# A change to a kernel

A Trainium2 kernel in Tile. Each change is traced through the code before it is run; then its result is given, and at the end why.

## The inputs

From the reference program:

~~~python
D_MODEL = 1024
BATCH = 1
SEQ = 1024
DEPTH = 1
DEC_BATCH = 8
DEC_SEQ = 4
PAST_LEN = 2048
PAGE_SIZE = 128
D_MIX = D_MODEL
N_ATTN_HEADS = 8
HEAD_DIM = 64
ATTN_WIDTH = N_ATTN_HEADS * HEAD_DIM
CONV_CH = D_MIX - ATTN_WIDTH
CONV_W = 3
D_FF = 2816
D_PROJ = 3 * ATTN_WIDTH + N_ATTN_HEADS + 3 * CONV_CH
Q_BLOCK = 128
EPS = 1e-6
FORGET_BIAS_LO = 2.0
FORGET_BIAS_HI = 10.0
kernel_name = 'hymba_fox_shortconv_macaron_step'
_drawn_inputs = setup_inputs
def setup_inputs(seed: int = 0) -> dict:
    key = jax.random.key(seed)
    ks = jax.random.split(key, 24)
    n_pages = PAST_LEN // PAGE_SIZE
    n_used = DEC_BATCH * n_pages
    n_pool = n_used + n_used // 4
    f32 = jnp.float32
    def nrm(k, shape, scale):
        return jax.random.normal(k, shape, f32) * scale
    def gain(k, n):
        return 1.0 + 0.02 * jax.random.normal(k, (DEPTH, n), f32)
    head_bias = jnp.linspace(FORGET_BIAS_LO, FORGET_BIAS_HI, N_ATTN_HEADS, dtype=f32)
    page_table = jax.random.permutation(ks[0], n_pool)[:n_used].reshape(DEC_BATCH, n_pages).astype(jnp.int32)
    return {
        'x_prompt': nrm(ks[1], (BATCH, SEQ, D_MODEL), 1.0),
        'x_sample': nrm(ks[2], (DEC_BATCH, DEC_SEQ, D_MODEL), 1.0),
        'cache_k': nrm(ks[3], (DEPTH, n_pool, PAGE_SIZE, N_ATTN_HEADS, HEAD_DIM), 1.0),
        'cache_v': nrm(ks[4], (DEPTH, n_pool, PAGE_SIZE, N_ATTN_HEADS, HEAD_DIM), 1.0),
        'cache_logf': jax.nn.log_sigmoid(head_bias + jax.random.normal(ks[5], (DEPTH, n_pool, PAGE_SIZE, N_ATTN_HEADS), f32)),
        'state_conv': nrm(ks[6], (DEPTH, DEC_BATCH, CONV_W - 1, CONV_CH), 1.0),
        'page_table': page_table,
        'g_ffn1': gain(ks[7], D_MODEL),
        'w1_ffn1': nrm(ks[8], (DEPTH, D_MODEL, D_FF), D_MODEL ** -0.5),
        'w3_ffn1': nrm(ks[9], (DEPTH, D_MODEL, D_FF), D_MODEL ** -0.5),
        'w2_ffn1': nrm(ks[10], (DEPTH, D_FF, D_MODEL), D_FF ** -0.5),
        'g_mix': gain(ks[11], D_MODEL),
        'w_in': nrm(ks[12], (DEPTH, D_MODEL, D_PROJ), D_MODEL ** -0.5),
        'b_f': head_bias + 0.3 * jax.random.normal(ks[13], (DEPTH, N_ATTN_HEADS), f32),
        'conv_w': nrm(ks[14], (DEPTH, CONV_W, CONV_CH), CONV_W ** -0.5),
        'g_attn_out': gain(ks[15], ATTN_WIDTH),
        'g_conv_out': gain(ks[16], CONV_CH),
        'w_out': nrm(ks[17], (DEPTH, D_MIX, D_MODEL), D_MIX ** -0.5),
        'g_ffn2': gain(ks[18], D_MODEL),
        'w1_ffn2': nrm(ks[19], (DEPTH, D_MODEL, D_FF), D_MODEL ** -0.5),
        'w3_ffn2': nrm(ks[20], (DEPTH, D_MODEL, D_FF), D_MODEL ** -0.5),
        'w2_ffn2': nrm(ks[21], (DEPTH, D_FF, D_MODEL), D_FF ** -0.5),
        'g_final': 1.0 + 0.02 * jax.random.normal(ks[22], (D_MODEL,), f32),
    }
def setup_inputs(seed=0):
    import zlib
    import numpy as np
    out = dict(_drawn_inputs(seed))
    spreads = {}
    factors = {'g_ffn1': 4.656, 'g_attn_out': 5.795, 'g_conv_out': 5.691, 'g_ffn2': 8.0, 'g_final': 2.822}
    for name, (base, spread) in spreads.items():
        noise = np.random.default_rng([zlib.crc32(name.encode()), seed]).standard_normal(out[name].shape)
        drawn = base * np.exp(spread * noise) if base else spread * noise
        out[name] = __import__('jax').numpy.asarray(drawn.astype(out[name].dtype))
    for name, factor in factors.items():
        out[name] = (out[name] * factor).astype(out[name].dtype)
    return out
~~~

## The kernel

This version passes the check below. Parts that the changes do not touch are left out, as marked.

~~~python
import math
from contextlib import ExitStack, nullcontext
import concourse.bass as bass
import concourse.tile as tile
from concourse import mybir
from concourse._compat import with_exitstack
F32 = mybir.dt.float32
F32R = mybir.dt.float32r
BF16 = mybir.dt.bfloat16
I32 = mybir.dt.int32
AF = mybir.ActivationFunctionType
ALU = mybir.AluOpType
AX = mybir.AxisListType
PSUM = bass.MemoryType.PSUM
DRAM = bass.MemoryType.DRAM
P = 128
D = 1024
KD = 8
FF = 2816
NF = FF // P
SEQ = 1024
NS = 32
NB = 8
NT = 4
H = 8
HD = 64
NHP = 4
TOK = SEQ + NS
CH = 264
NCH = 4
MC = 352
NMC = 3
PAGES = 16
PAST = PAGES * P
# ... lines 35 to 45 left out
C_BD = 256
C_SELQ = 768
C_MASKN = 776
C_ONEH = 840
C_SELH = 904
C_N = 1032
G_F1, G_MIX, G_F2, G_FIN, G_AT, G_CO, CW = 0, 8, 16, 24, 32, 36, 40
PRM_N = 52
class Step:
# ... lines 55 to 57 left out
        self.io = ios
        self.after = None
        self.turn = 0
        self.nrs = 2
    def load(self, src, n):
        raw = self.wp.tile([P, n], F32, tag="wraw", bufs=3, name="wraw")
# ... lines 64 to 66 left out
    def split(self, x, n):
        nc = self.nc
        self.turn = (self.turn + 1) % 8
        wp = self.wps[self.turn * len(self.wps) // 8]
        wh = wp.tile([P, n], F32R, tag="wh", bufs=4, name="wh")
        nc.scalar.copy(wh, x)
        wl = wp.tile([P, n], F32R, tag="wl", bufs=4, name="wl")
        nc.vector.tensor_sub(wl, x, wh)
        return wh, wl
    def weight(self, src, n, m=P):
        raw = self.load(src, n)
# ... lines 78 to 85 left out
        nc.tensor.matmul(ps, w[0], x[0], start=start, stop=False)
        nc.tensor.matmul(ps, w[0], x[1], start=False, stop=False)
        nc.tensor.matmul(ps, w[1], x[0], start=False, stop=stop)
    def dot(self, ps, ws, xs, start=True, stop=True):
# ... lines 90 to 93 left out
        return self.ps.tile([P, 512], F32, tag="g", bufs=8, name="ps")[:, :n]
# ... lines 95 to 109 left out
        nc.tensor.matmul(ps, self.ones_r, ah, start=True, stop=False)
        nc.tensor.matmul(ps, self.ones_r, al, start=False, stop=True)
# ... lines 112 to 135 left out
        nc.tensor.matmul(ps, self.ones_r, ah, start=True, stop=False)
        nc.tensor.matmul(ps, self.ones_r, al, start=False, stop=True)
# ... lines 138 to 140 left out
        nc.scalar.activation(rs, ps, AF.Sqrt, bias=self.eps, scale=1.0 / n)
        nc.vector.reciprocal(rs, rs)
        return rs
    def norm(self, ts, col, n, ps=None, short=True, then=None):
        ps = self.bank() if ps is None else ps
# ... lines 146 to 150 left out
        for i, t in enumerate(ts):
            for k in range(4):
                c = col + 4 * i + k
                self.scale(t[:, k, :], t[:, k, :], self.prm[:, c:c + 1], rs)
                if then and k % 2:
                    then(i, k - 1)
    def scale(self, t, x, g, rs):
        self.nc.vector.scalar_tensor_tensor(t, x, g, rs, ALU.mult, ALU.mult)
    def parts(self, hi, lo, x):
        self.nc.scalar.copy(hi, x)
        self.nc.vector.tensor_sub(lo, x, hi)
    def op_tile(self, i):
        return self.opp[i].tile([P, 4, CH], F32R, tag=f"op{i}", bufs=1, name=f"op{i}")
    def op_parts(self, pair, blk, x):
        hi, lo = self.op_tile(14 * pair + 2 * blk), self.op_tile(14 * pair + 2 * blk + 1)
        self.parts(hi, lo, x)
        return [(hi[:, k, :], lo[:, k, :]) for k in range(4)]
    def halves(self, pair, half, top, bot, ops):
        if half == 0:
# ... lines 170 to 175 left out
    def plain_part(self, tiles, ops):
        hi, lo = tiles
        self.parts(hi, lo, self.x1[0])
        ops["B12"] = [(hi[:, k, :], lo[:, k, :]) for k in range(4)]
# ... lines 180 to 193 left out
    def wtiles(self, name, x, w):
        wh, wl = self.split(x, 512)
        w[name] = [(wh[:, i:i + P], wl[:, i:i + P]) for i in range(0, 512, P)]
    def small(self, tag, bufs=2):
        return self.tmp.tile([P, CH], F32, tag=tag, bufs=bufs, name=tag)
    def plain(self, w1, w3, fs, p, ops, h_d, between=None):
        nc = self.nc
        ws = []
        for n, f in enumerate(fs):
# ... lines 203 to 207 left out
            ws.append(w)
            if n == 0 and between:
                between()
        for half in range(2):
            b = (("B11", "B21"), ("B12", "B22"))[half]
            for f, w in zip(fs, ws):
                pg, pu = self.bank(), self.bank()
                self.dot(pg, w["A11"] + w["A12"], ops[b[0]] + ops[b[1]])
                s = self.small(f"s{half}")
# ... lines 217 to 220 left out
                nc.gpsimd.dma_start(h_d[2 * p + half][:, f, :], t)
    def blocked(self, w1, w3, f, pairs, ops, h_d):
# ... lines 223 to 245 left out
        for n, p in order:
# ... lines 247 to 251 left out
            if n == 0:
                z["m1"] = small("m1")
                nc.scalar.copy(z["m1"], ps)
            elif n == 1:
                z["s0"] = small("s0")
                nc.vector.tensor_add(z["s0"], ps, z["m1"])
                nc.scalar.activation(z["s0"], z["s0"], AF.Silu)
# ... lines 259 to 261 left out
            elif n == 3:
                z["m5"] = small("m5")
                nc.scalar.copy(z["m5"], ps)
# ... lines 265 to 275 left out
            else:
                t = small("t")
                nc.vector.tensor_add(t, ps, z["u2"])
                nc.vector.tensor_mul(t, t, z["s0"])
# ... lines 280 to 286 left out
    def down(self, w2, h_d, hp, x_of, done, sections, hb, ends=False):
        nc = self.nc
        xs, accs, sums, sqs, late = {}, {}, {}, {}, []
        def final(c):
            if c in sums:
                nc.tensor.matmul(sums[c], self.ones, sqs[c], start=False, stop=True)
# ... lines 293 to 297 left out
        before = {}
        for n, (cs, f0, f1) in enumerate(sections):
# ... lines 300 to 311 left out
            for c in cs:
                hs[c] = []
                for f in range(f0, f1, 2):
                    u = used % hb
                    p, b = (hp[0], n0) if u < n0 else (hp[1], hb - n0)
                    h = p.tile([P, 2, 2, CH], F32R, tag="h", bufs=b, name="h")
                    used += 1
                    raw = h[:, 1].bitcast(F32)
# ... lines 320 to 322 left out
                    with self.tc.issue_after(tie) if tie else nullcontext():
                        ins[c] = nc.sync.dma_start(raw, h_d[c][:, f:f + 2, :]).ins
                    j += 1
                    self.parts(h[:, 0], h[:, 1], raw)
                    hs[c] += [(h[:, 0, i, :], h[:, 1, i, :]) for i in range(2)]
            live = j
            for d in range(KD):
                if d:
                    self.after = ins[cs[0]] if d < 2 else None
# ... lines 332 to 335 left out
                for c in cs:
# ... lines 337 to 339 left out
                    if late and d % 4 == 0 and c == cs[-1]:
# ... lines 341 to 346 left out
                    nc.vector.scalar_tensor_tensor(x, o, 0.5, x, ALU.mult, ALU.add)
                    if f1 < NF:
                        continue
                    if ends and end:
                        if d == 0:
                            sums[c] = self.bank()
                        else:
                            nc.tensor.matmul(sums[c], self.ones, sqs[c], start=d == 1, stop=False)
# ... lines 355 to 360 left out
                    if d == KD - 1:
                        late.append(c)
        for c in late:
            final(c)
@with_exitstack
def kernel_body(ctx: ExitStack, tc: tile.TileContext, io: dict):
    nc = tc.nc
    K = Step(tc, io)
    cp = ctx.enter_context(tc.tile_pool(name="cp", bufs=1, side="left"))
    K.wp = ctx.enter_context(tc.tile_pool(name="wp", bufs=1, side="left"))
    es_w = ExitStack()
    dp = ctx.enter_context(tc.tile_pool(name="dp", bufs=1, space=DRAM))
    def pool(es, name, side="right", **kw):
        return es.enter_context(tc.tile_pool(name=name, bufs=1, side=side, reuse_waits="tile", **kw))
    cst = cp.tile([P, C_N], F32, name="cst")
    prm = K.prm = cp.tile([P, PRM_N], F32, name="prm")
    bf = cp.tile([H, 1], F32, name="bf")
    ones = K.ones = cp.tile([P, P], F32, name="ones")
    K.ones_r = cp.tile([P, P], F32R, name="ones_r")
    K.eps = cp.tile([P, 1], F32, name="eps")
# ... lines 381 to 389 stand in the diff
    h2_d = [dp.tile([P, NF, CH], F32, name=f"h2_d{c}") for c in range(NCH)]
    qk_d = {(kind, t): [dp.tile([P, SEQ], F32, name=f"{kind}{j}_d{t}") for j in range(2)]
            for kind in "qk" for t in range(NHP)}
    v_d = [dp.tile([P, SEQ], F32, name=f"v_d{t}") for t in range(NHP)]
    co_d = [dp.tile([P, TOK], F32, name=f"co_d{t}") for t in range(4)]
    at_d = [dp.tile([P, TOK], F32, name=f"at_d{t}") for t in range(NHP)]
    qx_d = dp.tile([H, 4, SEQ], F32, name="qx_d")
    kx_d = dp.tile([H, 4, SEQ], F32, name="kx_d")
    K.wps = [K.wp, pool(es_w, "wp2", "left")]
    es_ps = ExitStack()
    K.ps = pool(es_ps, "ps1", space=PSUM)
    es_l, es_r = ExitStack(), ExitStack()
    K.opp = [pool(es_l, "op_l", "left")] * 14 + [pool(es_r, "op_r")] * 14
    K.tmp = pool(es_r, "t1")
    xp = pool(es_r, "x1")
    ops = [{}, {}]
    def first(c):
        ts = [xp.tile([P, 4, CH], F32, tag="x", bufs=4, name="x") for _ in range(2)]
        for i, t in enumerate(ts):
            if c == 0:
                for d in (0, 2):
                    nc.sync.dma_start(t[:, d:d + 2, :], io["xT"][c, :, 4 * i + d:4 * i + d + 2, :])
            else:
                nc.sync.dma_start(t, io["xT"][c, :, 4 * i:4 * i + 4, :])
        if c == 0:
            nc.gpsimd.dma_start(prm, io["prm"])
            nc.vector.memset(ones, 1.0)
            nc.vector.memset(K.eps, EPS)
            nc.scalar.activation(K.small("m5"), K.eps.broadcast_to([P, CH]), AF.Sqrt)
            nc.scalar.copy(K.ones_r, ones)
        if c == 0:
            hl = [[K.op_tile(2 * i + j) for j in range(2)] for i in range(2)]
            def then(i, k):
                K.parts(*(t[:, k:k + 2] for t in hl[i]), ts[i][:, k:k + 2])
            K.norm(ts, G_F1, D, short=False, then=then)
            K.x0 = ts
            for (hi, lo), name in zip(hl, ("B11", "B21")):
                ops[0][name] = [(hi[:, k, :], lo[:, k, :]) for k in range(4)]
            return
        K.norm(ts, G_F1, D, short=c < 2)
        K.halves(c // 2, c % 2, *ts, ops[c // 2])
    def second():
        first(1)
        K.plain_part([K.op_tile(24), K.op_tile(25)], ops[0])
    w1, w3 = io["w1a"], io["w3a"]
    first(0)
    K.plain(w1, w3, (0, 1), 0, ops[0], h1_d, second)
    K.blocks(0, ops[0])
    K.plain(w1, w3, (2,), 0, ops[0], h1_d)
    first(2)
    K.plain(w1, w3, (3,), 0, ops[0], h1_d)
    K.plain(w1, w3, (4,), 0, ops[0], h1_d)
    first(3)
    K.plain(w1, w3, (5,), 0, ops[0], h1_d)
# ... lines 444 to 449 stand in the diff
    es_l.close()
    es_r.close()
    es_x = ExitStack()
    xpool = pool(es_x, "xh", "right")
    XH = xpool.tile([P, KD, TOK], F32R, name="XH")
    XL = xpool.tile([P, KD, TOK], F32R, name="XL")
    with ExitStack() as es:
        hp = [pool(es, "h1", "left"), pool(es, "h1b", "left")]
        xp = pool(es, "x2")
        K.tmp = pool(es, "t2")
        def x_in(c):
            x = xp.tile([P, KD, CH], F32, tag="x", bufs=2, name="x")
            nc.sync.dma_start(x, io["xT"][c])
            return x
        def done1(c, x, ps):
            nc.gpsimd.dma_start(x_d[c], x)
            rs = K.rstd(ps, D)
            cs = slice(c * CH, (c + 1) * CH)
            for k0 in range(0, KD, 4):
                for d in range(k0, k0 + 4):
                    K.scale(x[:, d, :], x[:, d, :], gain(G_MIX, d), rs)
                K.parts(XH[:, k0:k0 + 4, cs], XL[:, k0:k0 + 4, cs], x[:, k0:k0 + 4, :])
        K.nrs = 1
        K.down(io["w2a"], h1_d, hp, x_in, done1, DOWN1, 16, False)
    es_ps.close()
    es_w.close()
    K.wps = [K.wp]
    with ExitStack() as es:
        smp = pool(es, "smp", "left")
        mix = pool(es, "mix", "left")
        pg = es.enter_context(tc.tile_pool(name="pg", bufs=3, space=PSUM, reuse_waits="tile"))
        psc = es.enter_context(tc.tile_pool(name="psc", bufs=2, space=PSUM, reuse_waits="tile"))
        ppv = es.enter_context(tc.tile_pool(name="ppv", bufs=1, space=PSUM, reuse_waits="tile"))
        ptr = es.enter_context(tc.tile_pool(name="ptr", bufs=2, space=PSUM, reuse_waits="tile"))
        pt = mix.tile([P, NB * PAGES], I32, name="pt")
        nc.sync.dma_start(pt, io["pt"].rearrange("b s -> (b s)").rearrange("(o n) -> o n", o=1)
                          .broadcast_to([P, NB * PAGES]))
        ptl = mix.tile([P, 2, PAGES], I32, name="ptl")
        for b in range(NB):
            nc.sync.dma_start(ptl[32 * (b % 4):32 * (b % 4) + 32, b // 4, :],
                              io["pt"][b:b + 1, :].broadcast_to([32, PAGES]))
        cin = mix.tile([P, 2], I32, name="cin")
        nc.sync.dma_start(cin, io["cin"])
# ... lines 493 to 513 stand in the diff
            K.dot(ps, ws, [(XH[:, k, cs], XL[:, k, cs]) for k in range(KD)])
            return ps
        def cols(c):
            return slice(c * MC, min((c + 1) * MC, SEQ)), min(MC, SEQ - c * MC)
        def proj(i, kind, t):
            ws = K.weight(io["w_in"][i], D)
            for c in range(NMC):
                ps = win(ws, c)
                cs, n = cols(c)
                hi = mix.tile([P, MC], F32R, tag="cg", bufs=3, name="zh")
                lo = mix.tile([P, MC], F32R, tag="zl", bufs=2, name="zl")
                if kind == "q":
                    nc.scalar.activation(hi, ps, AF.Copy, scale=0.125)
                    nc.vector.scalar_tensor_tensor(lo, ps, 0.125, hi, ALU.mult, ALU.subtract)
# ... lines 528 to 537 stand in the diff
                    nc.scalar.copy(hi, st)
                    nc.vector.tensor_sub(lo, st, hi)
                    nc.sync.dma_start(io["ko"][t, :, c * MC:(c + 1) * MC], st)
                    if c == NMC - 1:
                        nc.vector.tensor_copy(KS[:, t, :], st[:, n:MC])
                for dst, z in zip(qk_d[kind, t], (hi, lo)):
                    nc.sync.dma_start(dst[:, cs], z[:, :n].bitcast(F32))
                yield
        ext = mix.tile([P, 2, 2, NS], F32, name="ext")
        cq = mix.tile([P, 2], F32, name="cq")
        bN = mix.tile([P, 2, NS], F32, name="bN")
        def forget(other):
            raw = K.load(io["w_fl"], KD * H).rearrange("p (k h) -> p k h", h=H)
            wf = K.wp.tile([P, 512], F32R, tag="wh", bufs=4, name="wf")[:, :KD * (32 + H)]
            nc.vector.memset(wf.bitcast(F32), 0.0)
            wf = wf.rearrange("p (k m) -> p k m", k=KD)
            nc.scalar.copy(wf[:, :, :H], raw)
            nc.vector.tensor_sub(wf[:, :, 32:], raw, wf[:, :, :H])
            z = mix.tile([P, TOK], F32, tag="U", bufs=1, name="z")
            for c in range(NMC):
                if c == NMC - 1:
                    other()
                ps = pg.tile([P, 512], F32, tag="pg", name="pg")[:, :MC]
                cs = slice(c * MC, (c + 1) * MC)
                for k in range(KD):
                    for j, X in enumerate((XH, XL)):
                        nc.tensor.matmul(ps[:32 + H], wf[:, k, :], X[:, k, cs], start=k + j == 0,
                                         stop=k + j == KD)
                nc.scalar.activation(z[:H, cs], ps[:H], AF.Identity, bias=bf)
                nc.vector.tensor_add(z[:H, cs], ps[32:32 + H], z[:H, cs])
            zt = mix.tile([P, 9, H], F32, name="zt")
            nc.gpsimd.memset(zt, 0.0)
            pz = ptr.tile([P, 512], F32, tag="tr", name="pz")
            pzv = pz[:, 0:72].rearrange("p (j h) -> p j h", h=H)
            for j in range(9):
                n = min(P, TOK - j * P)
                nc.tensor.transpose(pzv[:n, j, :], z[:H, j * P:j * P + n], ident[:H, :H])
            nc.vector.tensor_copy(zt[:, 0:8, :], pzv[:, 0:8, :])
            nc.vector.tensor_copy(zt[:NS, 8, :], pzv[:NS, 8, :])
            zf = zt.rearrange("p j h -> p (j h)")
            e = mix.tile([P, 72], F32, name="e")
            s2 = mix.tile([P, 72], F32, name="s2")
            pl = mix.tile([P, 72], F32, name="pl")
            lf = mix.tile([P, 9, H], F32, name="lf")
            nc.scalar.activation(e, zf, AF.Abs)
            nc.scalar.activation(e, e, AF.Exp, scale=-1.0)
            nc.vector.tensor_scalar(s2, e, 2.0, None, ALU.add)
# ... lines 585 to 587 left out
            nc.vector.tensor_scalar(pl, s2, 1.0 / 19, None, ALU.mult)
            for n in range(17, 2, -2):
                nc.vector.scalar_tensor_tensor(pl, pl, 1.0 / n, s2, ALU.add, ALU.mult)
            nc.vector.scalar_tensor_tensor(pl, pl, 1.0, e, ALU.add, ALU.mult)
            nc.vector.tensor_scalar(zf, zf, 0.0, None, ALU.min)
            nc.vector.scalar_tensor_tensor(lf.rearrange("p j h -> p (j h)"), pl, -2.0, zf,
                                           ALU.mult, ALU.add)
            nc.sync.dma_start(io["fo"][0:SEQ, :].rearrange("(j p) h -> p j h", p=P), lf[:, 0:8, :])
            nc.sync.dma_start(io["fo"][SEQ:TOK, :], lf[:NS, 8, :])
            LF = mix.tile([P, TOK], F32, tag="U", bufs=1, name="LF")
            for j0 in range(0, 9, 4):
                pl2 = ptr.tile([P, 512], F32, tag="tr", name="pl2")
                w = 0
                for j in range(j0, min(j0 + 4, 9)):
                    n = min(P, TOK - j * P)
                    nc.tensor.transpose(pl2[:H, w:w + n], lf[:n, j, :], ident[:n, :n])
                    w += n
                nc.scalar.copy(LF[:H, j0 * P:j0 * P + w], pl2[:H, :w])
            T1 = smp.tile([P, PAST + P], F32, tag="S", bufs=1, name="T1")
            T2 = smp.tile([P, PAST + P], F32, tag="B", bufs=1, name="T2")
            C, CHI = T1[:H, 0:SEQ], T1[:H, SEQ:2 * SEQ]
            CLO, CN = T2[:H, 0:SEQ], T2[:H, SEQ:2 * SEQ]
            nc.vector.memset(CN, 1.0)
            nc.vector.tensor_tensor_scan(C, CN, LF[:H, 0:SEQ], zero[:H], ALU.mult, ALU.add)
            for r in range(2):
                nc.sync.dma_start(qx_d[:, r, :], CN)
                nc.sync.dma_start(kx_d[:, 2 + r, :], CN)
            nc.scalar.copy(CHI.bitcast(F32R), C)
            nc.vector.tensor_sub(CLO.bitcast(F32R), C, CHI)
            nc.sync.dma_start(qx_d[:, 2, :], CHI)
            nc.sync.dma_start(qx_d[:, 3, :], CLO)
            nc.vector.tensor_scalar(C, CHI, -1.0, None, ALU.mult)
            nc.vector.tensor_scalar(CN, CLO, -1.0, None, ALU.mult)
            nc.sync.dma_start(kx_d[:, 0, :], C)
            nc.sync.dma_start(kx_d[:, 1, :], CN)
            cn = mix.tile([P, NB, NT], F32, name="cn")
            LS = LF[:H, SEQ:TOK].rearrange("h (b t) -> h b t", t=NT)
# ... lines 625 to 639 stand in the diff
        qs = [proj(t, "q", t) for t in range(NHP)]
        forget(lambda: next(qs[0]))
        for g in qs:
            for _ in g:
# ... lines 644 to 660 stand in the diff
                        raw[:, s, :], src[bass.ds(page, 1)].rearrange("o p c -> p (o c)")))
# ... lines 662 to 688 stand in the diff
            for i in range(4):
                R = smp.tile([P, 4, P], F32, tag="R", bufs=4, name="R")
                for s in range(4):
# ... lines 692 to 794 stand in the diff
                cw = [prm[:, CW + 4 * i + t:CW + 4 * i + t + 1] for i in range(3)]
                U = mix.tile([P, TOK], F32, tag="U", bufs=1, name="U")
                E_ = mix.tile([P, NB, 2 + NT], F32, tag="E", bufs=2, name="E")
                nc.vector.memset(U[:, 0:2], 0.0)
                nc.sync.dma_start(E_[:, :, 0:2], io["state"][t])
                ws = K.weight(io["w_in"][16 + t], D)
                cg = []
                for c in range(NMC):
                    ps = win(ws, c)
                    g_ = mix.tile([P, MC], F32, tag="cg", bufs=3, name="cg")
                    nc.scalar.copy(g_, ps)
                    cg.append(g_)
                    yield
                ws = K.weight(io["w_in"][20 + t], D)
                for c in range(NMC):
                    ps = win(ws, c)
                    cs, n = cols(c)
                    nc.vector.tensor_mul(U[:, 2 + cs.start:2 + cs.stop], ps[:, :n], cg[c][:, :n])
                    if n < MC:
                        nc.vector.tensor_mul(E_[:, :, 2:], ps[:, n:].rearrange("p (b t) -> p b t", t=NT),
                                             cg[c][:, n:].rearrange("p (b t) -> p b t", t=NT))
                    yield
                q.dma_start(io["cpo"][t], U[:, SEQ:SEQ + 2])
                q.dma_start(io["cso"][t], E_[:, :, NT:])
                ys = []
                for c in range(NMC):
                    cs, n = cols(c)
                    y = mix.tile([P, MC], F32, tag="cg", bufs=3, name="y")
                    src = [U[:, i + cs.start:i + cs.stop] for i in range(3)]
                    nc.scalar.activation(y[:, :n], src[0], AF.Copy, scale=cw[0])
                    for i in (1, 2):
                        nc.vector.scalar_tensor_tensor(y[:, :n], src[i], cw[i], y[:, :n], ALU.mult, ALU.add)
                    if n < MC:
                        ye = y[:, n:].rearrange("p (b t) -> p b t", t=NT)
                        nc.scalar.activation(ye, E_[:, :, 0:NT], AF.Copy, scale=cw[0])
                        for i in (1, 2):
                            nc.vector.scalar_tensor_tensor(ye, E_[:, :, i:i + NT], cw[i], ye,
                                                           ALU.mult, ALU.add)
                    ys.append(y)
                ws = K.weight(io["w_in"][12 + t], D)
                for c in range(NMC):
                    ps = win(ws, c)
                    st = mix.tile([P, MC], F32, tag="st", bufs=3, name="st")
                    nc.vector.tensor_mul(st, ps, ys[c])
                    q.dma_start(co_d[t][:, c * MC:(c + 1) * MC], st)
                    yield
        def values():
            for t in range(NHP):
                ws = K.weight(io["w_in"][8 + t], D)
                for c in range(NMC):
                    ps = win(ws, c)
                    cs, n = cols(c)
                    st = mix.tile([P, MC], F32, tag="st", bufs=3, name="st")
                    nc.scalar.copy(st, ps)
                    nc.sync.dma_start(v_d[t][:, cs], st[:, :n])
                    nc.sync.dma_start(io["vo"][t, :, c * MC:(c + 1) * MC], st)
                    if n < MC:
                        nc.vector.tensor_copy(VT[:, t, :], st[:, n:MC])
                    yield
            vnew()
        def chain(*gs):
            for g_ in gs:
                yield from g_
        A = chain(sample(0), sample(1))
        due = 0.0
        for work, rate in ((chain(*(proj(NHP + t, "k", t) for t in range(NHP))), RK),
                           (values(), RV), (conv(), RC)):
            for _ in work:
                due += rate
                while due >= 1:
# ... lines 865 to 869 left out
    for t in range(NHP):
        nc.gpsimd.dma_start(at_d[t][:, SEQ:TOK], atS[:, t, :])
# ... lines 872 to 874 left out
    with ExitStack() as es:
        ap_ = pool(es, "ap", "left")
        ptr = pool(es, "ptr2", space=PSUM)
        ppv = pool(es, "ppv2", space=PSUM)
        pss = pool(es, "pss", space=PSUM)
        RX = HD + 4
        K.tmp = ap_
        def conv_norm(c, co, ps=None):
            cs = slice(c * CH, (c + 1) * CH)
            for t in range(4):
                nc.sync.dma_start(co[:, t, :], co_d[t][:, cs])
            K.norm([co], G_CO, 512, ps, short=c < 3)
            hi, lo = (opc.tile([P, 4, CH], F32R, tag=f"op{14 + 4 * c + j}", bufs=1, name="opc")
                      for j in range(2))
            K.parts(hi, lo, co)
            xo[c] = [(hi[:, k, :], lo[:, k, :]) for k in range(4)]
        def load_v(hp):
            vt = ap_.tile([P, SEQ], F32, tag="vt", bufs=1, name="vt")
            nc.sync.dma_start(vt, v_d[hp])
            V = ap_.tile([P, 8, 2, HD], F32R, tag="V", bufs=2, name="V")
            VF = ap_.tile([P, 8, HD], F32, tag="VF", bufs=2, name="VF")
            for j0 in range(0, 8, 4):
                pt_ = ptr.tile([P, 512], F32, tag="tr", bufs=2, name="ptv")
                for j in range(4):
                    nc.tensor.transpose(pt_[:, j * P:(j + 1) * P],
                                        vt[:, (j0 + j) * P:(j0 + j + 1) * P], ident)
                pv_ = pt_.rearrange("p (j a d) -> p j a d", j=4, a=2)
                nc.scalar.copy(V[:, j0:j0 + 4, 0, :], pv_[:, :, 0, :])
                nc.vector.tensor_sub(V[:, j0:j0 + 4, 1, :], pv_[:, :, 0, :], V[:, j0:j0 + 4, 0, :])
                nc.scalar.copy(VF[:, j0:j0 + 4, :], pv_[:, :, 1, :])
            return V, VF
        def load_qk(h):
            hp, pr = h // 2, slice(HD * (h % 2), HD * (h % 2) + HD)
            KA, KB, QA, QB = (ap_.tile([P, SEQ], F32R, tag=n, bufs=2, name=n)
                              for n in ("KA", "KB", "QA", "QB"))
            (qh, ql), (kh, kl) = qk_d["q", hp], qk_d["k", hp]
            for dst, src in ((KA[:HD], kh[pr, :]), (KA[HD:], kh[pr, :]),
                             (QA[:HD], qh[pr, :]), (QA[HD:], ql[pr, :]),
                             (KB[:HD], kl[pr, :]), (KB[HD:RX], kx_d[h]),
                             (QB[:HD], qh[pr, :]), (QB[HD:RX], qx_d[h])):
                ins = nc.sync.dma_start(dst.bitcast(F32), src)
# ... lines 916 to 918 left out
        def logits(h, i):
            KA, KB, QA, QB = qk[h]
            nk = (i + 1) * P
            qs = slice(i * P, (i + 1) * P)
            S = pss.tile([P, SEQ], F32, tag="S", bufs=2, name="S")
            for k0 in range(0, nk, 512):
                k1 = min(k0 + 512, nk)
                last = k1 == nk
                nc.tensor.matmul(S[:, k0:k1], QA[:, qs], KA[:, k0:k1], start=True, stop=False)
                nc.tensor.matmul(S[:, k0:k1], QB[:RX, qs], KB[:RX, k0:k1], start=False, stop=not last)
                if last:
                    nc.tensor.matmul(S[:, nk - P:nk], idb, diag, start=False, stop=True)
            nm = ap_.tile([P, 1], F32, tag="nm", bufs=4, name="nm")
            nc.vector.tensor_reduce(nm, S[:, :nk], AX.X, ALU.max, negate=True)
            Pr = ap_.tile([P, SEQ], F32, tag="Pr", bufs=PRB, name="Pr")
            sm = ap_.tile([P, 1], F32, tag="sm", bufs=4, name="sm")
            nc.scalar.activation(Pr[:, :nk], S[:, :nk], AF.Exp, bias=nm, accum_out=sm)
            nc.vector.reciprocal(sm, sm)
            nc.vector.tensor_scalar(Pr[:, :nk], Pr[:, :nk], sm, None, ALU.mult)
            return Pr
        def flip(h, i, Pr, pt2):
            c0 = P * (i % 2)
            for j0 in range(0, i + 1, 4):
                n = min(4, i + 1 - j0)
                pt_ = ptr.tile([P, 512], F32, tag="tr", bufs=2, name="ptp")
                for j in range(n):
                    nc.tensor.transpose(pt_[:, j * P:(j + 1) * P],
                                        Pr[:, (j0 + j) * P:(j0 + j + 1) * P], ident)
                pv_ = pt_[:, :n * P].rearrange("p (j q) -> p j q", q=P)
                hi = pt2[0][:, j0:j0 + n, c0:c0 + P]
                nc.scalar.copy(hi, pv_)
                if h not in NATIVE:
                    nc.vector.tensor_sub(pt2[1][:, j0:j0 + n, c0:c0 + P], pv_, hi)
        def weigh(h, m, pt2):
            V, VF = vs[h // 2]
            pr = slice(HD * (h % 2), HD * (h % 2) + HD)
            O = ppv.tile([P, 512], F32, tag="pv", bufs=2, name="O")
            nj = 2 * m + 2
            for j in range(nj):
                c0 = P if j == nj - 1 else 0
                if h in NATIVE:
                    nc.tensor.matmul(O[:HD, c0:256], VF[:, j, :], pt2[0][:, j, c0:], start=j == 0,
# ... lines 961 to 966 left out
            if h in NATIVE:
                nc.scalar.copy(at[pr], O[:HD, :256])
            else:
                nc.scalar.copy(at[pr], O[HD:, :256])
                nc.vector.tensor_add(at[pr], O[:HD, :256], at[pr])
            nc.sync.dma_start(at_d[h // 2][pr, 256 * m:256 * m + 256], at[pr])
        qk, vs, prs, pts = {}, {}, {}, {}
        blocks = [(h, 2 * m + j) for h in range(H) for m in range(4) for j in range(2)]
        qk[0] = load_qk(0)
        def ahead(n):
            if n < len(blocks):
                h, i = blocks[n]
                prs[n] = logits(h, i)
                if n % 8 == 0 and h + 1 < H:
# ... lines 981 to 985 left out
        for n, (h, i) in enumerate(blocks):
# ... lines 987 to 994 left out
            if n in CONV_AT:
                conv_norm(n == CONV_AT[1], ap_.tile([P, 4, CH], F32, tag="co", bufs=1, name="co"),
                          ppv.tile([P, 512], F32, tag="pv", bufs=2, name="pco")[:, :CH])
# ... lines 998 to 1001 left out
    K.ps = pool(es_ps, "ps2", space=PSUM)
# ... lines 1003 to 1010 left out
        ps, bufs = (xp0, 2) if c == 0 else (xp, 6)
        return [ps.tile([P, 4, CH], F32, tag="x", bufs=bufs, name="x") for _ in range(2)]
    with ExitStack() as es:
# ... lines 1014 to 1016 left out
        def attn_norm(c):
            cs = slice(c * CH, (c + 1) * CH)
            a = op_l.tile([P, 4, CH], F32, tag=f"op{4 + c}", bufs=1, name="a")
            for t in range(NHP):
                nc.sync.dma_start(a[:, t, :], at_d[t][:, cs])
            K.norm([a], G_AT, 512, short=c < 2)
            hi, lo = (K.op_tile((16, 20, 24, 8)[c] + j) for j in range(2))
# ... lines 1024 to 1064 left out
    K.after = None
# ... lines 1066 to 1071 left out
    hp = [pool(ctx, "h2", "left"), pool(ctx, "h2b", "left")]
# ... lines 1073 to 1092 left out
def _constants(np):
# ... lines 1094 to 1100 left out
    for g in range(2):
        b, q = 4 * g + r // 32, r % NT
        bb, tt = np.arange(NS) // NT, np.arange(NS) % NT
# ... lines 1104 to 1139 left out
def _results(np, r):
# ... lines 1141 to 1144 left out
    kp, ks = heads(r["ko"])
    vp, vs = heads(r["vo"])
    fo = r["fo"]
    cp = r["cpo"].reshape(512, 2).T.reshape(1, 1, 2, 512)
    cs = r["cso"].reshape(512, NB, 2).transpose(1, 2, 0).reshape(1, NB, 2, 512)
# ... lines 1150 to 1152 left out
def kernel(**inputs):
# ... lines 1154 to 1160 left out
    io = {k: nc.dram_tensor("in_" + k, v.shape, _mybir.dt.from_np(v.dtype), kind="ExternalInput").ap()
          for k, v in arrays.items()}
    for k, shape in _OUTS.items():
        io[k] = nc.dram_tensor("out_" + k, shape, F32, kind="ExternalOutput").ap()
# ... lines 1165 to 1168 left out
~~~

## The check

Each version is built for the chip and then run in the instruction-level simulator with its race detector on. The run must end, and the outputs must be finite and agree with the reference within bounds. A version can fail by a data race, a semaphore race, a deadlock, NaN or inf, wrong values, a read of memory that it has not written, or a refusal by the build. The simulator fills memory that was never written with NaN and refuses most reads of bytes that still belong to an earlier tile. Tile gives a tile its slot at its first write; tiles of one tag take their slots in the order in which the code first writes them, while other ready work may be reordered; a deadlock over slots is found when the kernel is built.

## Change 1, to the kernel above

~~~diff
--- before.py
+++ after.py
@@ -381,9 +381,15 @@
     idb = cp.tile([P, P], BF16, name="idb")
     diag = cp.tile([P, P], BF16, name="diag")
     atS = cp.tile([P, NHP, NS], F32, name="atS")
+    mrow = cp.tile([P, 4 * NS], F32, name="mrow")
     ident = cst[:, C_ID:C_ID + P]
     def gain(col, k):
         return prm[:, col + k:col + k + 1]
+    def by_pair(dst, rows):
+        for hp in range(NHP):
+            for b4 in range(4):
+                r = 32 * hp + 8 * b4
+                nc.sync.dma_start(dst[r:r + 8], rows(32 * b4 + 8 * hp))
     x_d = [dp.tile([P, KD, CH], F32, name=f"x_d{c}") for c in range(NCH)]
     x2_d = [dp.tile([P, KD, CH], F32, name=f"x2_d{c}") for c in range(NCH)]
     h1_d = [dp.tile([P, NF, CH], F32, name=f"h1_d{c}") for c in range(NCH)]
@@ -444,6 +450,7 @@
     K.blocks(1, ops[1])
     nc.sync.dma_start(cst, io["cst"])
     nc.sync.dma_start(bf, io["bf"])
+    by_pair(mrow, lambda r: io["cst"][r:r + 8, C_MASKN:C_MASKN + 4 * NS])
     nc.vector.tensor_copy(idb, ident)
     nc.vector.tensor_copy(diag, cst[:, C_DIAG:C_DIAG + P])
     K.up(w1, w3, N0A, ops, h1_d)
@@ -493,21 +500,22 @@
         idx = mix.tile([P, NB * PAGES], I32, name="idx")
         nc.vector.tensor_scalar(idx, pt, P, None, ALU.mult)
         nc.vector.tensor_tensor(idx, idx, cin[:, 0:1].broadcast_to([P, NB * PAGES]), ALU.add)
+        ido = mix.tile([P, 2, PAGES], I32, name="ido")
+        nc.vector.tensor_scalar(ido, ptl, H, None, ALU.mult)
+        nc.vector.tensor_tensor(ido.rearrange("p g s -> p (g s)"), ido.rearrange("p g s -> p (g s)"),
+                                cin[:, 1:2].broadcast_to([P, 2 * PAGES]), ALU.add)
         idl = mix.tile([P, 2, PAGES], I32, name="idl")
-        nc.vector.tensor_scalar(idl, ptl, H, None, ALU.mult)
-        nc.vector.tensor_tensor(idl.rearrange("p g s -> p (g s)"), idl.rearrange("p g s -> p (g s)"),
-                                cin[:, 1:2].broadcast_to([P, 2 * PAGES]), ALU.add)
+        by_pair(idl, lambda r: ido[r:r + 8])
         def gather(dst, src, ix):
             nc.gpsimd.indirect_dma_start(out=dst, out_offset=None, in_=src,
                                          in_offset=bass.IndirectOffsetOnAxis(ap=ix, axis=0))
-        QZ = smp.tile([P, NHP, NB, 2, H, NT], F32R, name="QZ")
-        nc.gpsimd.memset(QZ.rearrange("p a b c d e -> p (a b c d e)").bitcast(F32), 0.0)
+        QZ = smp.tile([P, 2, NHP, 160], F32, name="QZ")
+        nc.gpsimd.memset(QZ.rearrange("p g a c -> p (g a c)"), 0.0)
+        QD = QZ.rearrange("p g a (b c) -> p g a b c", c=40)
         KS = mix.tile([P, NHP, NS], F32, name="KS")
         VT = mix.tile([P, NHP, NS], F32, name="VT")
-        VSh = smp.tile([P, NHP * P], F32R, name="VSh")
-        VSl = smp.tile([P, NHP * P], F32R, name="VSl")
-        nc.gpsimd.memset(VSh.bitcast(F32), 0.0)
-        nc.gpsimd.memset(VSl.bitcast(F32), 0.0)
+        VS = smp.tile([P, NHP * P], F32, name="VS")
+        nc.gpsimd.memset(VS, 0.0)
         def win(ws, c, m=P):
             ps = pg.tile([P, 512], F32, tag="pg", name="pg")[:m, :MC]
             cs = slice(c * MC, (c + 1) * MC)
@@ -528,10 +536,10 @@
                     if c == NMC - 1:
                         for hh in range(2):
                             pr = slice(HD * hh, HD * hh + HD)
-                            h = 2 * t + hh
-                            for j, z in enumerate((hi, lo)):
-                                src = z[pr, n:MC].rearrange("p (b t) -> p b t", t=NT)
-                                nc.vector.tensor_copy(QZ[pr, t, :, j, h, :], src)
+                            for g in range(2):
+                                src = ps[pr, n + 16 * g:n + 16 * g + 16].rearrange("p (b t) -> p b t", t=NT)
+                                nc.scalar.activation(QD[pr, g, t, :, NT * hh:NT * hh + NT], src, AF.Copy,
+                                                     scale=0.125)
                 else:
                     st = mix.tile([P, MC], F32, tag="st", bufs=3, name="st")
                     nc.scalar.copy(st, ps)
@@ -625,15 +633,17 @@
             nc.vector.tensor_copy(cn[:H, :, 0:1], LS[:, :, 0:1])
             for t in range(1, NT):
                 nc.vector.tensor_add(cn[:H, :, t:t + 1], cn[:H, :, t - 1:t], LS[:, :, t:t + 1])
+            selh = mix.tile([P, P], F32, name="selh")
+            nc.vector.tensor_copy(selh[:H].rearrange("h (a b c) -> h a b c", a=NHP, c=8),
+                                  cst[:H, C_SELH:C_SELH + P].rearrange("h (b a c) -> h a b c", a=NHP, c=8))
             pcn = ptr.tile([P, 512], F32, tag="tr", name="pcn")[:, :NS]
-            nc.tensor.matmul(pcn, cst[:H, C_SELH:C_SELH + P], cn[:H].rearrange("h b t -> h (b t)"),
-                             start=True, stop=True)
+            nc.tensor.matmul(pcn, selh[:H], cn[:H].rearrange("h b t -> h (b t)"), start=True, stop=True)
             for g in range(2):
                 m = ext[:, g, 0, :]
-                nc.vector.tensor_mul(m, pcn, cst[:, C_ONEH + NS * g:C_ONEH + NS * (g + 1)])
+                nc.vector.tensor_mul(m, pcn, mrow[:, NS * (2 + g):NS * (3 + g)])
                 nc.vector.tensor_reduce(cq[:, g:g + 1], m, AX.X, ALU.add)
                 nc.vector.scalar_tensor_tensor(bN[:, g, :], pcn, -1.0,
-                                               cst[:, C_MASKN + NS * g:C_MASKN + NS * (g + 1)],
+                                               mrow[:, NS * g:NS * (g + 1)],
                                                ALU.mult, ALU.add)
         zero = mix.tile([P, 1], F32, name="zero")
         nc.vector.memset(zero, 0.0)
@@ -644,17 +654,17 @@
                 pass
         n_pool = io["kc"].shape[0]
         issued = []
-        chunks = [(io[src], b, j) for g in range(2) for src in ("kc", "vc")
-                  for b in range(4 * g, 4 * g + 4) for j in range(8)]
-        raws, parts = [], []
+        chunks = []
+        for g in range(2):
+            chunks += [(io["kc"], 4 * g + b, j) for j in range(4) for b in range(4)]
+            chunks += [(io["vc"], 4 * g + b, j) for b in range(4) for j in range(4)]
+        raws = []
         def fetch():
-            if len(raws) == len(chunks):
-                return
             src, b, j = chunks[len(raws)]
-            raw = smp.tile([P, 2, 512], F32, tag="kvraw", bufs=4, name="kvraw")
-            for s in range(2):
-                col = b * PAGES + (PAGES - 1 - (2 * j + s))
-                if s == 0:
+            raw = smp.tile([P, 4, 512], F32, tag="kvraw", bufs=4, name="kvraw")
+            for s in range(4):
+                col = b * PAGES + (PAGES - 1 - (4 * j + s))
+                if s % 2 == 0:
                     with (tc.issue_after(issued[-8].ins) if len(issued) >= 8 else nullcontext()):
                         page = nc.sync.value_load(pt[0:1, col:col + 1], min_val=0, max_val=n_pool - 1)
                     issued.append(nc.sync.dma_start(
@@ -662,27 +672,14 @@
                 else:
                     gather(raw[:, s, :], src.rearrange("n p c -> (n p) c"), idx[:, col:col + 1])
             raws.append(raw)
-        def split():
-            if len(parts) == len(chunks):
-                return
-            raw = raws[len(parts)]
-            hi = smp.tile([P, 2, 512], F32R, tag="kvh", bufs=2, name="kvh")
-            nc.scalar.copy(hi, raw)
-            lo = smp.tile([P, 2, 512], F32R, tag="kvl", bufs=2, name="kvl")
-            nc.vector.tensor_sub(lo, raw, hi)
-            parts.append((hi, lo))
         taken = []
         new = []
         def kv_chunk():
             n = len(taken)
             while len(raws) < min(n + 4, len(chunks)):
                 fetch()
-                if len(parts) < len(raws) - 1:
-                    split()
-            while len(parts) < min(n + 2, len(chunks)):
-                split()
             taken.append(n)
-            return parts[n]
+            return raws[n]
         gates = {}
         def load_gates(g):
             gates[g] = []
@@ -692,103 +689,93 @@
                     col = PAGES - 1 - (4 * i + s)
                     gather(R[:, s, :], io["lf"], idl[:, g, col:col + 1])
                 gates[g].append(R)
+        def quarter(hp):
+            return slice(32 * hp, 32 * hp + 32)
         def sample(g):
+            if g == 0:
+                load_gates(0)
             S = smp.tile([P, PAST + P], F32, tag="S", bufs=1, name="S")
             nc.gpsimd.memset(S[:, PAST + NS:], NEG)
-            for b4 in range(4):
-                if g == 0 and b4 == 1:
-                    load_gates(0)
-                if b4 == 1:
-                    B = smp.tile([P, PAST + P], F32, tag="B", bufs=1, name="B")
-                    nc.vector.memset(B[:, 0:1], 0.0)
-                    for i, R in enumerate(gates[g]):
-                        n = 512 if i < 3 else 511
-                        nc.vector.tensor_tensor_scan(B[:, 512 * i + 1:512 * i + 1 + n],
-                                                     ones[:, 0:1].broadcast_to([P, n]),
-                                                     R.rearrange("p s k -> p (s k)")[:, :n],
-                                                     B[:, 512 * i:512 * i + 1], ALU.mult, ALU.add)
-                b = 4 * g + b4
-                rows = slice(32 * b4, 32 * b4 + 32)
-                for j2 in range(4):
-                    ps = psc.tile([P, 512], F32, tag="sc", name="sc")
-                    for half in range(2):
-                        hi, lo = kv_chunk()
-                        for hp in range(NHP):
-                            q = QZ[:, hp, b].rearrange("p c h t -> p (c h t)")
-                            o = ps[:64, 256 * half:256 * half + 256]
-                            ks = slice(hp * P, hp * P + P)
-                            nc.tensor.matmul(o, q, hi[:, :, ks], start=hp == 0, stop=False)
-                            nc.tensor.matmul(o, q, lo[:, :, ks], start=False, stop=hp == NHP - 1)
-                    dst = S[rows, 512 * j2:512 * j2 + 512]
-                    nc.scalar.activation(dst, ps[32:64, :], AF.Identity, bias=cq[rows, g:g + 1])
-                    nc.vector.tensor_add(dst, ps[:32, :], dst)
-                    yield
+            B = smp.tile([P, PAST + P], F32, tag="B", bufs=1, name="B")
+            nc.vector.memset(B[:, 0:1], 0.0)
+            for i, R in enumerate(gates[g]):
+                n = 512 if i < 3 else 511
+                nc.vector.tensor_tensor_scan(B[:, 512 * i + 1:512 * i + 1 + n],
+                                             ones[:, 0:1].broadcast_to([P, n]),
+                                             R.rearrange("p s k -> p (s k)")[:, :n],
+                                             B[:, 512 * i:512 * i + 1], ALU.mult, ALU.add)
+            for j in range(4):
+                ps = psc.tile([P, 512], F32, tag="sc", name="sc")
+                for b4 in range(4):
+                    raw = kv_chunk()
+                    for hp in range(NHP):
+                        nc.tensor.matmul(ps[quarter(hp)], QZ[:, g, hp, 32 * b4:32 * b4 + 32],
+                                         raw[:, :, hp * P:hp * P + P], start=b4 == 0, stop=b4 == 3)
+                    if b4 < 3:
+                        yield
+                ks = slice(512 * j, 512 * j + 512)
+                nc.vector.scalar_tensor_tensor(S[:, ks], ps, cq[:, g:g + 1], B[:, ks], ALU.add, ALU.add)
+                yield
             pn = ptr.tile([P, 512], F32, tag="tr", name="pn")[:, :NS]
-            QN = smp.tile([P, NHP, 4, 32], F32, tag="M", bufs=1, name="QN")
-            q4 = QZ[:, :, 4 * g:4 * g + 4].rearrange("p a b c h t -> p a b c (h t)")
-            nc.vector.tensor_add(QN, q4[:, :, :, 0, :], q4[:, :, :, 1, :])
+            QN = smp.tile([P, NHP, 32], F32, tag="QN", bufs=1, name="QN")
+            nc.vector.tensor_copy(QN.rearrange("p a (b c) -> p a b c", c=8), QD[:, g, :, :, :8])
             for hp in range(NHP):
-                nc.tensor.matmul(pn, QN[:, hp].rearrange("p b r -> p (b r)"),
-                                 KS[:, hp, :], start=hp == 0, stop=hp == NHP - 1)
+                nc.tensor.matmul(pn[quarter(hp)], QN[:, hp, :], KS[:, hp, :], start=True, stop=True)
             nc.vector.scalar_tensor_tensor(S[:, PAST:PAST + NS], pn, cq[:, g:g + 1], bN[:, g, :],
                                            ALU.add, ALU.add)
-            nc.vector.tensor_add(S[:, 0:PAST], S[:, 0:PAST], B[:, :PAST])
             nm = mix.tile([P, 1], F32, tag="nm", bufs=2, name="nm")
             nc.vector.tensor_reduce(nm, S[:, 0:PAST + NS], AX.X, ALU.max, negate=True)
             sm = mix.tile([P, 1], F32, tag="sm", bufs=2, name="sm")
             nc.scalar.activation(S, S, AF.Exp, bias=nm, accum_out=sm)
             nc.vector.reciprocal(sm, sm)
-            nc.vector.tensor_scalar(S, S, sm, None, ALU.mult)
+            if g == 0:
+                load_gates(1)
             yield
-            PTs = [smp.tile([P, PAGES + 1, 2, 2, 32], F32R, tag=t, bufs=1, name="PT") for t in ("PT", "B")]
+            PT = smp.tile([P, PAGES + 1, P], F32, tag="PT", bufs=1, name="PT")
             for s0 in range(0, PAGES + 1, 4):
                 n = min(4, PAGES + 1 - s0)
                 pt_ = ptr.tile([P, 512], F32, tag="tr", name="pt_")
                 for s in range(n):
                     nc.tensor.transpose(pt_[:, s * P:(s + 1) * P], S[:, (s0 + s) * P:(s0 + s + 1) * P], ident)
-                pv_ = pt_[:, :n * P].rearrange("p (s a b r) -> p a s b r", a=2, b=2, r=32)
-                for b2, PT in enumerate(PTs):
-                    nc.scalar.copy(PT[:, s0:s0 + n, :, 0, :], pv_[:, b2])
-                    nc.vector.tensor_sub(PT[:, s0:s0 + n, :, 1, :], pv_[:, b2], PT[:, s0:s0 + n, :, 0, :])
+                nc.scalar.copy(PT[:, s0:s0 + n].rearrange("p s r -> p (s r)"), pt_[:, :n * P])
                 if s0 == 4:
                     yield
-            for b2, PT in enumerate(PTs):
+            yield
+            while not new:
                 yield
-                if g == 0 and b2 == 1:
-                    load_gates(1)
-                M = smp.tile([P, 512], F32, tag="M", bufs=1, name="M")
-                for bb in range(2):
-                    b4 = 2 * b2 + bb
-                    b = 4 * g + b4
-                    pv = ppv.tile([P, 512], F32, tag="pv", name="pv")[:64, :]
-                    for j in range(8):
-                        hi, lo = kv_chunk()
-                        for s in range(2):
-                            w = PT[:, 2 * j + s, bb].rearrange("p c r -> p (c r)")
-                            nc.tensor.matmul(pv, w, hi[:, s, :], start=j == 0 and s == 0, stop=False)
-                            nc.tensor.matmul(pv, w, lo[:, s, :], start=False, stop=False)
-                        if j % 2:
-                            yield
-                    while not new:
+            pv = ppv.tile([P, 512], F32, tag="pv", name="pv")
+            for b4 in range(4):
+                cs = slice(P * b4, P * b4 + P)
+                for j in range(4):
+                    raw = kv_chunk()
+                    for s in range(4):
+                        for hp in range(NHP):
+                            nc.tensor.matmul(pv[quarter(hp), cs], PT[:, 4 * j + s, quarter(hp)],
+                                             raw[:, s, hp * P:hp * P + P], start=j == 0 and s == 0, stop=False)
+                    if j < 3:
                         yield
-                    w = PT[:, PAGES, bb].rearrange("p c r -> p (c r)")
-                    nc.tensor.matmul(pv, w, new[0], start=False, stop=False)
-                    nc.tensor.matmul(pv, w, new[1], start=False, stop=True)
-                    nc.vector.tensor_mul(M[64 * bb:64 * bb + 64, :], pv, cst[:64, C_BD:C_BD + 512])
-                po = ptr.tile([P, 512], F32, tag="tr", name="po")
-                b = 4 * g + 2 * b2
                 for hp in range(NHP):
-                    nc.tensor.matmul(po[:, 8 * hp:8 * hp + 8], M[:, hp * P:(hp + 1) * P],
-                                     cst[:, C_SELQ:C_SELQ + 8], start=True, stop=True)
-                nc.vector.tensor_copy(atS[:, :, 4 * b:4 * b + 8],
-                                      po[:, :32].rearrange("p (a c) -> p a c", a=NHP))
+                    nc.tensor.matmul(pv[quarter(hp), cs], PT[:, PAGES, quarter(hp)],
+                                     new[0][:, hp * P:hp * P + P], start=False, stop=True)
+                yield
+            M = smp.tile([P, 512], F32, tag="M", bufs=1, name="M")
+            nc.scalar.activation(M, pv, AF.Copy, scale=sm)
+            po = ptr.tile([P, 512], F32, tag="tr", name="po")
+            for b4 in range(4):
+                nc.tensor.transpose(po[:, P * b4:P * b4 + P], M[:, P * b4:P * b4 + P], ident)
+            rows = po.rearrange("p (b a c q) -> p b a c q", b=4, a=NHP, c=4)
+            for b4 in range(4):
+                b = 4 * g + b4
+                for hh in range(2):
+                    pr = slice(HD * hh, HD * hh + HD)
+                    nc.vector.tensor_copy(atS[pr, :, NT * b:NT * b + NT],
+                                          rows[pr, b4, :, b4, NT * hh:NT * hh + NT])
         def vnew():
             pv_ = ptr.tile([P, 512], F32, tag="tr", name="pvn")
             for t in range(NHP):
                 nc.tensor.transpose(pv_[:NS, t * P:(t + 1) * P], VT[:, t, :], ident)
-            nc.scalar.copy(VSh[:NS], pv_[:NS])
-            nc.vector.tensor_sub(VSl[:NS], pv_[:NS], VSh[:NS])
-            new.extend((VSh, VSl))
+            nc.scalar.copy(VS[:NS], pv_[:NS])
+            new.append(VS)
         def conv():
             for t in range(4):
                 q = nc.gpsimd if t == 3 else nc.sync
~~~

### Trace

1. Hunks in order.
 - Constants: new `mrow` [P,128] F32 in `cp`; helper `by_pair` with 16 small DMAs.
 - After `K.blocks(1, ...)`: `mrow` is filled from `io["cst"]`.
 - Mix setup: `ido` is added and `idl` becomes a permuted copy. `QZ` becomes F32 [P,2,4,160] with view `QD`. `VS` replaces `VSh/VSl`.
 - `proj` q: ScalarE writes `QD` from PSUM.
 - `forget`: `selh`; masks come from `mrow`.
 - Chunks: 4 pages per `kvraw` tile; the hi/lo split is removed.
 - `sample`: quadrant matmuls into `sc`, `tr`, `pv`; new `QN`, `PT`, `M`, output transposes.
 - `vnew`: one `VS`.

2. Row map. The old row is 32·b4+8·hp+4·hh+t; the new one is 32·hp+8·b4+4·hh+t. `by_pair` writes `dst[r:r+8]` with r=32hp+8b4 from `rows(32 * b4 + 8 * hp)`. Trips: (0,0) gives 0 from 0; (1,2) gives 48 from 72; (3,3) gives 120 from 120. The 16 blocks of 8 cover all 128 rows, so `mrow` and `idl` are fully written. `ido` comes from `ptl`, whose rows 32·(b%4) and column b//4 cover everything. Columns 776..903 hold MASKN (64) and ONEH (64), so `NS*g` and `NS*(2+g)` select the right 32.

3. `selh`. Source column 32b+8a+c goes to 32a+8b+c, which is the same permutation. Only `selh[:H]` is written and only that is read. `pcn` then has the new row order, matching `mrow`, `cq` and `bN`.

4. Does the 40-wide spacing select one sample? Data sits at 40b..40b+7. Window b4=0 is 0..31 and holds 0..7 at column 0. b4=1 is 32..63 and holds 40..47 at column 8. b4=3 is 96..127 and holds 120..127 at column 24. No window catches a second block, and the remaining columns are zero from the gpsimd memset. The writes `QD[pr, g, t, :, NT*hh:...]` are [64,4,4], from `ps[pr, n+16g:...]` with n=320, so columns 320..335 and 336..351. The shapes agree. All q projections are drained before `A` starts.

5. Score matmuls. `lhsT` is [128,32], moving is [128,4,128]=512 columns, output is one full bank on 32 partitions starting at 0/32/64/96. Both operands are plain F32. The Trainium skill's TensorE page allows column tiles at those starts, and its PSUM page says float32r forces the whole column group, but no F32R operand remains here. Do the `start` flags clash? `start=b4==0` is raised once per hp, each in its own quadrant. The Trainium skill's page on PSUM makes the zero region bank × quadrant, so the four open groups are independent. All four use the same full row tile (K=128), so the row-tile collision does not arise.

6. `pv`. For b4=1, `start` at j=0,s=0 clears bits for the whole bank in the quadrant, columns 0..127 included. That group ended with the `new[0]` matmul, and clearing touches bits, not data. Nothing adds to columns 0..127 again. The groups are sequential, so the partial sums survive.

7. `kvraw` ring. At n=0, raws 0..3 are fetched. At n=1, raw 4 takes raw 0's slot, after raw 0's matmuls have been written. At n=60, raw 63 is the last fetch; the `min` bound stops further ones. Calls are 16+16 per g, 64 in total, equal to the list. K order is j then b, V order is b then j, both as consumed. Pages are 15-(4j+s), the same as the `R` order. `issue_after(issued[-8])` now points four tiles back, to an already earlier SP instruction, so it adds no cycle. Whether an omitted line calls `fetch` without its removed guard is not visible.

8. Other slots. `S` and `B` follow `T1`/`T2`, whose accessors are all emitted earlier. `load_gates(1)` comes after the g=0 scans, so the four `R` slots are free. `B(1)` comes after the j=3 read of `B(0)`. `PT`, `M`, `QN` and `pv` each begin after the last reader of their predecessor. `sm` is now read late, but bufs=2 holds both. Banks: 3+2+1+2=8.

9. Is `KS` written before `pn` reads it? The old code made 16 yields (4×4) before `pn`; the new one makes 4·(3+1)=16. The rates are unchanged, so `pn` still falls in the 17th step. `new` is guarded by `while not new: yield`, now earlier, and `values()` fills it independently of `A`.

10. `S` coverage: four 512-column blocks, 32 from `pn`, and the tail from the NEG memset, so exp reads only written columns. The add is (ps+cq)+B, with one PSUM tensor input. `B` covers 0..2047: 1+3·512+511=2048. `PT` is unnormalised; `M` applies `scale=sm` per row, the same row order as `S`. Block 16's padded keys meet zero rows of `VS`; both sides are finite.

11. Output. `po[d, 128·b4+r] = M[r, 128·b4+d]`. The view `(b a c q)` splits r=32a+8c+q with q of 8. `rows[pr, b4, :, b4, 4hh:4hh+4]` selects sample b4, every pair and the right head half, [64,4,4] like `atS[pr, :, 4b:4b+4]`. `QN` copies [P,4,4,8]; contraction with `KS` uses zeros in the other half's partitions, so heads do not mix.

12. Space. `smp` old: 8192+4096+16384+16384+26112+2048+8192=81408. New: 5120+2048+32768+26112+2048+512+8192=76800. `mix` gains 640 and `cp` 512, so this phase shrinks. The 512 bytes of `mrow` also persist through the up and down phases; those totals depend on tags in omitted lines and cannot be formed.

13. DMA order: `idl` is read by gathers only after 16 SBUF-to-SBUF DMAs; Tile tracks these as tile accesses and generates the waits. The removed split took only its own engine copies away; PE now waits on the raw DMAs directly.

14. No fault is found. The riskiest new access is the set of four quadrant groups sharing one bank with `start=b4==0`, closed by the bank × quadrant zero region and the 32-row output slices. The residual risk is `mrow`'s 512 bytes in a tight phase and unseen callers of `fetch`. The forecast is a pass.

Verdict before the run: it passes the check (chance of passing: 82 in 100).

### Result

The version passed the check. It also gave the right result on a Trainium2 chip.

## Why change 1 passed

A near version read memory that it had not written, or went out of bounds:

~~~text
RuntimeError: Attempt to read data for sbuf tensor KS_9724 (id: 1343) accessed memory that's potentially conflicting with
  - h_8058 (line 317, id: 1112)
~~~

From that version to this one:

~~~diff
--- before.py
+++ after.py
@@ -705,11 +705,4 @@
                                              R.rearrange("p s k -> p (s k)")[:, :n],
                                              B[:, 512 * i:512 * i + 1], ALU.mult, ALU.add)
-            pn = ptr.tile([P, 512], F32, tag="tr", name="pn")[:, :NS]
-            QN = smp.tile([P, NHP, 32], F32, tag="QN", bufs=1, name="QN")
-            nc.vector.tensor_copy(QN.rearrange("p a (b c) -> p a b c", c=8), QD[:, g, :, :, :8])
-            for hp in range(NHP):
-                nc.tensor.matmul(pn[quarter(hp)], QN[:, hp, :], KS[:, hp, :], start=True, stop=True)
-            nc.vector.scalar_tensor_tensor(S[:, PAST:PAST + NS], pn, cq[:, g:g + 1], bN[:, g, :],
-                                           ALU.add, ALU.add)
             for j in range(4):
                 ps = psc.tile([P, 512], F32, tag="sc", name="sc")
@@ -724,4 +717,11 @@
                 nc.vector.scalar_tensor_tensor(S[:, ks], ps, cq[:, g:g + 1], B[:, ks], ALU.add, ALU.add)
                 yield
+            pn = ptr.tile([P, 512], F32, tag="tr", name="pn")[:, :NS]
+            QN = smp.tile([P, NHP, 32], F32, tag="QN", bufs=1, name="QN")
+            nc.vector.tensor_copy(QN.rearrange("p a (b c) -> p a b c", c=8), QD[:, g, :, :, :8])
+            for hp in range(NHP):
+                nc.tensor.matmul(pn[quarter(hp)], QN[:, hp, :], KS[:, hp, :], start=True, stop=True)
+            nc.vector.scalar_tensor_tensor(S[:, PAST:PAST + NS], pn, cq[:, g:g + 1], bN[:, g, :],
+                                           ALU.add, ALU.add)
             nm = mix.tile([P, 1], F32, tag="nm", bufs=2, name="nm")
             nc.vector.tensor_reduce(nm, S[:, 0:PAST + NS], AX.X, ALU.max, negate=True)
~~~

The easiest break is the order in which the code is emitted. `KS` is filled only by `nc.vector.tensor_copy(KS[:, t, :], st[:, n:MC])`, in the last column block of each "k" projection. Its final piece is therefore the 12th item of that work (4 projections of 3 blocks). The sample generator `A` is interleaved with those items by `due += rate`. In this version the `pn` matmuls stand after the `for j in range(4)` loop, which yields 3+1 times per trip. That is 16 yields, so `KS` is first read on the 17th resumption. The replaced code also yielded 4·4=16 times before `pn`, and the diff leaves the rates alone.

The near version placed `pn` before that loop, so it ran on the first resumption of `A`, with no yield ahead of it. The message shows the result: a read of `KS` touched bytes that still conflict with `h`, a tile of the earlier down phase. Moving the block below the loop is the only difference between the two. The deciding rule comes from the code and the checker: a tile orders a read only after a write already emitted, and most reads of bytes never written under the new name are refused. The values of `RK`, `RV` and `RC` are not printed, so the margin beyond 16 yields cannot be counted.

The trace in hindsight. Step 9 decided it: it asked whether `KS` is written before `pn` reads it and counted 16 yields in both versions, which recounts correctly. Step 9 rests on rates in left-out lines: equal yields and an untouched rate carry the old order over, but do not show its margin. Step 14 named the quadrant groups as the riskiest access, while the near version shows the yield position of `pn` to be at least as fragile. The pass settles step 12's doubt about the 512 bytes of `mrow` and step 7's doubt about unseen callers of `fetch`. The chip result supports the quadrant groups of steps 5 and 6.

To carry over. When a block moves inside a generator interleaved with the producers of its inputs, count the yields before its first read and compare them with the item that performs the last write.
